# A change to a kernel

A Trainium2 kernel in Tile. Each change is traced through the code before it is run; then its result is given, and at the end why.

## The inputs

From the reference program:

~~~python
D_MODEL = 1024
BATCH = 1
SEQ = 2048
DEPTH = 1
CHUNK = 64
QBLOCK = 128
HEAD_DIM = 64
MIX_WIDTH = D_MODEL
A_HEADS = 4
A_WIDTH = A_HEADS * 2 * HEAD_DIM
B_HEADS = 8
B_WIDTH = B_HEADS * HEAD_DIM
IN_WIDTH = 6 * 512
D_FF = ((8 * D_MODEL // 3 + 255) // 256) * 256
PLE_DIM = 256
ROPE_THETA = 10000.0
LN_EPS = 1e-5
DEEPNORM_ALPHA = (2.0 * DEPTH) ** 0.25
DEEPNORM_BETA = (8.0 * DEPTH) ** -0.25
kernel_name = "hymba_diff_stickbreak_deepnorm_encoder"
_first_inputs = setup_inputs
_narrow_inputs = setup_inputs
~~~

The reference program's inputs, by name, type and shape:

~~~text
x: float32 [1, 2048, 1024]
p: float32 [1, 1, 2048, 256]
ln_emb_g: float32 [1024]
ln_emb_b: float32 [1024]
w_in: float32 [1, 1024, 3072]
lam_q1: float32 [1, 64]
lam_k1: float32 [1, 64]
lam_q2: float32 [1, 64]
lam_k2: float32 [1, 64]
subln_g: float32 [1, 128]
w_out: float32 [1, 1024, 1024]
ln1_g: float32 [1, 1024]
ln1_b: float32 [1, 1024]
w_ffn_gate: float32 [1, 1024, 2816]
w_ffn_up: float32 [1, 1024, 2816]
w_ffn_down: float32 [1, 2816, 1024]
ln2_g: float32 [1, 1024]
ln2_b: float32 [1, 1024]
w_ple_gate: float32 [1, 1024, 1024]
b_ple_gate: float32 [1, 1024]
w_ple_proj: float32 [1, 256, 1024]
ln3_g: float32 [1, 1024]
ln3_b: float32 [1, 1024]
~~~

## The kernel

This version passes the check below. Parts that the changes do not touch are left out, as marked.

~~~python
import math
from contextlib import ExitStack
import numpy as np
import concourse.bass as bass
import concourse.tile as tile
from concourse import mybir
from concourse.masks import make_identity
F32 = mybir.dt.float32
F32R = mybir.dt.float32r
BF16 = mybir.dt.bfloat16
AF = mybir.ActivationFunctionType
ALU = mybir.AluOpType
AX = mybir.AxisListType
PSUM = bass.MemoryType.PSUM
DRAM = bass.MemoryType.DRAM
S = 2048
D = 1024
KT = D // 128
FF = 2816
NF = FF // 128
PLE = 256
TG = 512
NTG = S // TG
EPS = 1e-5
ALPHA = 2.0 ** 0.25
NEG = -1e30
LAM_INIT = 0.8 - 0.6 * math.exp(-0.3 * 0)
RS = 2.0 ** -11
PE = mybir.EngineType.PE
SHARE, SLACK, NCH, WB = 1.6, 1.5, 9, 2.0
class Ring:
    def __init__(self, *pools):
        self.slots = [p for p, n in pools for _ in range(n)]
        self.sizes = dict((id(p), n) for p, n in pools)
        self.i = 0
    def tile(self, shape, dtype, name, tag):
        p = self.slots[self.i % len(self.slots)]
        self.i += 1
        return p.tile(shape, dtype, name=name, tag=tag, bufs=self.sizes[id(p)])
def trunk(tc, ctx, a, out):
    nc = tc.nc
    vec, act, pe, pool, sync = nc.vector, nc.scalar, nc.tensor, nc.gpsimd, nc.sync
    def f(t):
        return t.bitcast(F32)
    const = ctx.enter_context(tc.tile_pool(name="const", bufs=1))
    dram = ctx.enter_context(tc.tile_pool(name="scratch", bufs=1, space=DRAM))
    h0_d = dram.tile([S, D], F32, name="h0_d")
    qA_d = dram.tile([8, 2, 64, S], F32, name="qA_d")
    kA_d = dram.tile([8, 2, 64, S], F32, name="kA_d")
    qB_d = dram.tile([8, 2, 64, S], F32, name="qB_d")
    kB_d = dram.tile([8, 2, 64, S], F32, name="kB_d")
    vA_d = dram.tile([S, 4, 2, 128], F32, name="vA_d")
    vB_d = dram.tile([S, 8, 2, 64], F32, name="vB_d")
    mix_d = dram.tile([KT, 128, S], F32, name="mix_d")
    hT_d = dram.tile([NTG - 1, KT, 128, 2, TG], F32, name="hT_d")
    ident = const.tile([128, 128], F32, name="ident")
    make_identity(nc, ident)
    identb = const.tile([128, 128], BF16, name="identb")
    vec.tensor_copy(identb, ident)
    maskA = const.tile([128, 64], BF16, name="maskA")
    pool.memset(maskA, 0.0)
    pool.memset(maskA[0:64], NEG)
    maskB = const.tile([128, 128], BF16, name="maskB")
# ... lines 64 to 66 left out
    mhalf = const.tile([128, 4], F32, name="mhalf")
    pool.memset(mhalf, -0.5)
    epst = const.tile([128, 1], F32, name="epst")
    pool.memset(epst, EPS)
    ones = const.tile([128, 1], F32, name="ones")
    pool.memset(ones, 1.0)
    neglam = const.tile([128, 1], F32, name="neglam")
    gs2 = const.tile([128, 1], F32, name="gs2")
    with tc.tile_pool(name="lamp", bufs=1) as lp:
        lam = lp.tile([128, 4, 64], F32, name="lam")
        for j, n in enumerate(("lam_q1", "lam_k1", "lam_q2", "lam_k2")):
            sync.dma_start(out=lam[:, j], in_=a[n].to_broadcast([128, 64]))
        pr = lp.tile([128, 2, 64], F32, name="pr")
        vec.tensor_tensor(out=pr, in0=lam[:, 0:4:2], in1=lam[:, 1:4:2], op=ALU.mult)
        sm = lp.tile([128, 2], F32, name="sm")
        vec.tensor_reduce(out=sm, in_=pr, axis=AX.X, op=ALU.add)
        ee = lp.tile([128, 2], F32, name="ee")
        act.activation(out=ee, in_=sm, func=AF.Exp)
        vec.tensor_tensor(out=neglam, in0=ee[:, 1:2], in1=ee[:, 0:1], op=ALU.subtract)
        vec.tensor_scalar(out=neglam, in0=neglam, scalar1=-LAM_INIT, scalar2=None, op0=ALU.add)
        gcol = lp.tile([128, 1], F32, name="gcol")
        sync.dma_start(out=gcol, in_=a["subln_g"])
        vec.tensor_scalar(out=gs2, in0=gcol, scalar1=(1.0 - LAM_INIT) * RS, scalar2=None, op0=ALU.mult)
    def mm3(ps, lh, ll, rh, rl, first, last):
        pe.matmul(ps, lh, rh, start=first, stop=False)
        pe.matmul(ps, lh, rl, start=False, stop=False)
        pe.matmul(ps, ll, rh, start=False, stop=last)
    def split(src, hi, lo, lo_eng=None, scale=None, early=0):
        if early:
            with tc.high_priority(early):
                return split(src, hi, lo, lo_eng, scale)
        if scale is None:
            act.activation(out=hi, in_=src, func=AF.Copy)
            (lo_eng or vec).tensor_tensor(out=lo, in0=src, in1=f(hi), op=ALU.subtract)
        else:
            act.activation(out=hi, in_=src, func=AF.Copy, scale=scale)
            (lo_eng or vec).scalar_tensor_tensor(out=lo, in0=src, scalar=scale, in1=f(hi),
                                                 op0=ALU.mult, op1=ALU.subtract)
    def load_gb(gp, *names):
        res = []
        for name in names:
            hs = []
            for i in range(2):
                t = gp.tile([128, 512], F32, name="gb", tag="gb")
                sync.dma_start(out=t, in_=a[name][:, 512 * i:512 * i + 512].to_broadcast([128, 512]))
                hs.append(t)
            res.append(hs)
        return res
    def layer_norm(sp, src, dst, g, b):
        st = sp.tile([128, 2, 6], F32, name="st", tag="st")
        for j in range(2):
            vec.bn_stats(out=st[:, j], in_=src[:, 512 * j:512 * j + 512])
        mv = sp.tile([128, 2], F32, name="mv", tag="mv")
        vec.bn_aggr(out=mv, in_=st)
        rstd = sp.tile([128, 2], F32, name="rstd", tag="rstd")
        pool.tensor_tensor(out=rstd[:, 1:2], in0=mv[:, 1:2], in1=epst, op=ALU.add)
        pool.tensor_tensor(out=rstd[:, 0:1], in0=rstd[:, 1:2], in1=mhalf[:, 0:1], op=ALU.pow)
        hs = [slice(0, 512), slice(512, 1024)]
        for j in range(2):
            vec.scalar_tensor_tensor(out=src[:, hs[j]], in0=src[:, hs[j]], scalar=mv[:, 0:1], in1=g[j],
                                     op0=ALU.subtract, op1=ALU.mult)
        for j in range(2):
            vec.scalar_tensor_tensor(out=dst[:, hs[j]], in0=src[:, hs[j]], scalar=rstd[:, 0:1], in1=b[j],
                                     op0=ALU.mult, op1=ALU.add)
    def to_T(tp, tag, hp, src_tiles, res):
        for k in range(KT):
            ps = tp.tile([128, TG], F32, name="ps", tag=tag)
            for j in range(4):
                pe.transpose(ps[:, 128 * j:128 * j + 128], src_tiles[j][:, 128 * k:128 * k + 128], ident)
            t = hp.tile([128, 2, TG], F32R, name="hT", tag="hT")
            split(ps, t[:, 0], t[:, 1])
            res.append(t)
            yield 0.44
    def load_w(wp, src, tag="w"):
        n = list(src.shape[1:])
        raw = rp.tile([128] + n, F32, name="raw", tag="raw")
        sync.dma_start(out=raw, in_=src)
        w = wp.tile([128, 2] + n, F32R, name="w", tag=tag)
        split(raw, w[:, 0], w[:, 1], lo_eng=pool)
        return w
    def drain(g):
        for _ in g:
            pass
    def merge(*streams):
        drain(merged(*streams))
    def merged(*streams):
        st = [[x[0], float(x[1]), 0.0, x[2] if len(x) > 2 else 0.0] for x in streams]
        while st:
            s = min(st, key=lambda s: s[3] + (1 - s[3]) * s[2] / s[1])
            try:
                cost = next(s[0])
                s[2] += cost
                yield cost
            except StopIteration:
                st.remove(s)
    def traced(since):
        res = []
        for i in reversed(nc.cur_bb.bb.instructions):
            if i.engine == PE:
                if i.name == since:
                    break
                res.append(i)
        return res
    def last_pe():
        return next(i.name for i in reversed(nc.cur_bb.bb.instructions) if i.engine == PE)
    class Pace:
        def __init__(self, share, slack):
            self.share, self.slack = share, slack
            self.lead, self.end = [], 0.0
            self.at, self.n = 0.0, 0
        def leading(self, g, weight=1.0):
            for c in g:
                self.end += weight * c
                self.lead.append((self.end, last_pe()))
        def fill(self, g, ahead=False):
            last = last_pe()
            for c in g:
                pos = self.share * (self.at - self.slack)
                new = traced(last)
                last = new[0].name if new else last
                while self.n < len(self.lead) - 1 and self.lead[self.n + 1][0] <= pos:
                    self.n += 1
                if pos > 0:
                    for i in new:
                        tc.add_manual_dep(i, self.lead[self.n][1], mybir.DependencyInfo(
                            mybir.DependencyClass.NoSync, mybir.DependencyReason.DATA), reason="Pace")
                self.at += c
                if ahead and pos > self.end:
                    break
    def w_cols(wp, w0, n, tag="w"):
        if n == 512:
            return [load_w(wp, a["w_in"][128 * k:128 * k + 128, w0:w0 + n], tag) for k in range(KT)]
        ws = [load_w(wp, a["w_in"][256 * k:256 * k + 256, w0:w0 + n].rearrange("(r p) c -> p r c", p=128), tag)
              for k in range(KT // 2)]
        return [w[:, :, r] for w in ws for r in range(2)]
    def project(c, hT, tg, wp, op, pp, js=None, ws=None):
        c0 = tg * TG
        if c in (0, 1):
            cs = op.tile([128, 2, TG], F32, name="cs", tag="cs", bufs=1)
# ... lines 206 to 208 left out
            for j in js:
                ws = ws or w_cols(wp, 512 * c + 256 * j, 256)
                ps = []
                for hf in range(2):
                    p_ = pp.tile([128, TG], F32, name="pj", tag="pj")
# ... lines 214 to 219 left out
                t = [op.tile([128, 2, TG], F32, name=f"rt{i}", tag="hl") for i in range(2)]
# ... lines 221 to 225 left out
                for hf in range(2):
                    hl = op.tile([128, 2, TG], F32R, name="hl", tag="hl")
# ... lines 228 to 232 left out
        if c in (3, 4):
            dst = qB_d if c == 3 else kB_d
            for j in range(2):
                ws = w_cols(wp, 512 * c + 256 * j, 256)
                for m in range(2 * j, 2 * j + 2):
                    p_ = pp.tile([128, TG], F32, name="pj", tag="pj")
# ... lines 239 to 243 left out
                    hl = op.tile([128, 2, TG], F32R, name="hl", tag="hl")
# ... lines 245 to 249 left out
        for i in range(512 // n):
            if n == 256:
                ws = w_cols(wp, 512 * c + n * i, n)
            for j in range(4):
                p_ = pp.tile([128, n], F32, name="pj", tag="pj")
# ... lines 255 to 259 left out
                hl = op.tile([128, nh, 2, hd], F32R, name="hl", tag="hl")
                split(p_.rearrange("p (h e) -> p h e", h=nh), hl[:, :, 0], hl[:, :, 1])
                sync.dma_start(out=dst[c0 + t0:c0 + t0 + 128, 4 * i:4 * i + 4], in_=f(hl))
    def stage_embed(hp, op, pp2):
        with ExitStack() as es:
            pl = lambda n, bufs, **kw: es.enter_context(
                tc.tile_pool(name=n, bufs=bufs, reuse_waits="tile", side="right", **kw))
# ... lines 267 to 270 left out
            def embed(tg):
                tiles = []
                for j in range(4):
                    r0 = tg * TG + j * 128
                    ht = xp.tile([128, D], F32, name="ht", tag="ht")
                    sync.dma_start(out=ht, in_=a["x"][r0:r0 + 128])
                    if not gb:
                        gb.extend(load_gb(gp, "ln_emb_g", "ln_emb_b"))
                    layer_norm(sp, ht, ht, *gb)
                    sync.dma_start(out=h0_d[r0:r0 + 128], in_=ht)
                    tiles.append(ht)
                return tiles
            wres = {}
            def chunks(tg, hT, cs):
                for c in cs:
                    if c not in wres:
                        wres[c] = w_cols(w1 if c == 2 else w4, 512 * c, 512 if c == 2 else 256, f"w{c}")
                    yield from project(c, hT, tg, None, op, pp, (0,), wres[c])
            def turn(tg, tiles, hT):
                yield from to_T(tp, "tp", hp, tiles, hT)
                for k in range(KT):
                    if tg:
                        sync.dma_start(out=hT_d[tg - 1, k], in_=f(hT[k]))
# ... lines 294 to 306 left out
    QG = 256
    HP = 200
    def heads_a(seq, kv, st, kp, ep, wp, sp, op, sc, tp, vp):
        for h, qg in seq:
            box = []
            cs = 4 * (qg * 2 + 1.5) * 128 * 2 / 2400 + 0.2
            gens = [(scores_a(h, qg, *kv[h], box, kp, ep, sp, sc), cs)]
            if st["pend"] is not None:
                gens.append(st["pend"])
            if st["tail"] is not None:
                gens.append((tail_a(*st["tail"], sp, op, tp), 1.0, 0.05))
            yield from merged(*gens)
            st["tail"], st["nt"] = st["nt"], []
            st["pend"] = (sums_a(h, qg, box, st["nt"], wp, op, tp, vp), (qg + 1) * 1.07, 0.25)
    def heads_end(st, sp, op, tp):
        yield from merged(st["pend"], (tail_a(*st["tail"], sp, op, tp), 1.0, 0.05))
        yield from tail_a(*st["nt"], sp, op, tp)
    def scores_a(h, qg, kts, vts, box, kp, ep, sp, sc):
        q0 = qg * QG
        kb = q0 // 512
        if vts[kb] is None:
            for m in range(2):
                kt = kp.tile([128, 512], F32R, name="kt", tag="kt", bufs=12)
# ... lines 330 to 332 left out
            vt = kp.tile([128, 4, 2, 128], F32R, name="vt", tag="vt", bufs=6)
# ... lines 334 to 337 left out
        for m in range(2):
            qt = kp.tile([128, 2, QG], F32R, name="qt", tag="qt", bufs=4)
# ... lines 340 to 343 left out
        ws = []
        l0s = sp.tile([128, 2], F32, name="l0s", tag="l0s")
        for t in range(2):
            nk = q0 + 128 * (t + 1)
            es_, ls = [], []
            for m in range(2):
                e = [ep.tile([128, 1024], F32, name=f"e{m}", tag=f"e{m}", bufs=8 if m == 0 else 4)
# ... lines 351 to 353 left out
                mx = sp.tile([128, 4], F32, name="mx", tag="mx")
                for i, (k0, w) in enumerate(parts):
                    ps = sc.tile([128, 512], F32, name="ps", tag="sc")
# ... lines 357 to 366 left out
                l = sp.tile([128, 3], F32, name="l", tag="l")
# ... lines 368 to 379 left out
            r = sp.tile([128, 1], F32, name="r", tag="r")
# ... lines 381 to 390 left out
    def sums_a(h, qg, box, tail, wp, op, tp, vp):
        q0 = qg * QG
        ws, l0s, vts = box
        av = vp.tile([128, QG], F32, name="av", tag="av")
        last = q0 // 128 + 1
        def turned(i):
            ps = tp.tile([128, 2, QG], F32, name="pt", tag="tp")
            wt = wp.tile([128, 2, 2, QG], F32R, name="wt", tag="wt", bufs=3)
            for u in range(2):
                for j in range(2):
                    if i + u <= q0 // 128 + j:
                        pe.transpose(ps[:, u, 128 * j:128 * j + 128],
                                     ws[j][(i + u) // 8][:, 128 * ((i + u) % 8):128 * ((i + u) % 8) + 128], ident)
            if i + 1 < last:
                split(ps, wt[:, 0], wt[:, 1], early=HP)
            else:
                split(ps[:, 0], wt[:, 0, 0], wt[:, 1, 0], early=HP)
                split(ps[:, 1, 128:], wt[:, 0, 1, 128:], wt[:, 1, 1, 128:], early=HP)
            return wt
# ... lines 410 to 424 left out
        y = op.tile([128, QG], F32, name="y", tag="y", bufs=2)
        act.activation(out=y, in_=av, func=AF.Copy)
        sq = op.tile([128, QG], F32, name="sq", tag="sq", bufs=1)
        act.activation(out=sq, in_=av, func=AF.Square, scale=RS)
        tail.extend((h, q0, y, sq, l0s))
    def tail_a(h, q0, y, sq, l0s, sp, op, tp):
        ss = tp.tile([128, 2], F32, name="ss", tag="tp")
        for t in range(2):
            pe.matmul(ss[:, t:t + 1], sq[:, 128 * t:128 * t + 128], ones, start=True, stop=True)
        le = sp.tile([128, 2], F32, name="le", tag="le", bufs=2)
        vec.scalar_tensor_tensor(out=le, in0=l0s, scalar=EPS, in1=l0s, op0=ALU.mult, op1=ALU.mult)
        den = sp.tile([128, 2], F32, name="den", tag="den", bufs=2)
        vec.scalar_tensor_tensor(out=den, in0=ss, scalar=1.0 / 128.0, in1=le, op0=ALU.mult, op1=ALU.add)
        rst = sp.tile([128, 2], F32, name="rst", tag="rst", bufs=2)
        pool.tensor_tensor(out=rst, in0=den, in1=mhalf[:, 0:2], op=ALU.pow)
        yield 0.5
        rb = tp.tile([128, QG], F32, name="rb", tag="tp")
        for t in range(2):
            pe.transpose(rb[:, 128 * t:128 * t + 128], rst[:, t:t + 1].to_broadcast([128, 128]), ident)
        vec.scalar_tensor_tensor(out=y, in0=y, scalar=gs2, in1=rb, op0=ALU.mult, op1=ALU.mult)
# ... lines 445 to 447 left out
    def group_b(tg, ep, oms, sp, kp, wp, op, sc, tp, vp):
# ... lines 449 to 451 left out
        def scores(blk, u):
            h, c, sub = blk
            if sub == 0 and u == 0:
                if c == tg:
                    qt = kp.tile([128, 2, TG], F32R, name="qt", tag="qt", bufs=2)
# ... lines 457 to 459 left out
                    cy = sp.tile([128, 4], F32, name="cy", tag="cy") if tg else None
                    st["q"] = qt, cy
                kt = kp.tile([128, 512], F32R, name="kt", tag="kt", bufs=2)
                sync.dma_start(out=f(kt), in_=kB_d[h, :, :, 512 * c:512 * c + 512].rearrange("s d t -> (s d) t"))
                vt = kp.tile([128, 4, 2, 64], F32R, name="vt", tag="vt", bufs=3)
# ... lines 465 to 471 left out
            diag = c == tg
            w = 128 * (t + 1) if diag else 512
            ps = sc.tile([128, 512], F32, name="ps", tag="sc")
            pe.matmul(ps[:, :w], qt[:, 0, 128 * t:128 * t + 128], kt[:, :w], start=True, stop=False)
            pe.matmul(ps[:, :w], qt[:, 1, 128 * t:128 * t + 128], kt[:, :w], start=False, stop=not diag)
            if diag:
# ... lines 478 to 480 left out
            be = ep.tile([128, 512], F32, name="be", tag="be", bufs=6)
            pr = ep.tile([128, 513], F32, name="pr", tag="pr", bufs=2)
# ... lines 483 to 492 left out
        def turned(blk, p):
            h, c, sub = blk
            ws, vt = st[blk]
            pt = tp.tile([128, 2, 256], F32, name="pt", tag="tp")
            wt = wp.tile([128, 2, 2, 256], F32R, name="wt", tag="wt")
            cut = c == tg and p == sub
            for u in range(2):
                for j in range(u if cut else 0, 2):
                    i = 2 * p + u
                    pe.transpose(pt[:, u, 128 * j:128 * j + 128], ws[j][:, 128 * i:128 * i + 128], ident)
            if cut:
                split(pt[:, 0], wt[:, 0, 0], wt[:, 1, 0])
                split(pt[:, 1, 128:], wt[:, 0, 1, 128:], wt[:, 1, 1, 128:])
            else:
                split(pt, wt[:, 0], wt[:, 1])
            return wt, cut
        def sums(blk, p, wt, cut):
            h, c, sub = blk
            vt = st[blk][1]
            if c == tg and sub == 0 and p == 0:
                st["av"] = vp.tile([128, TG], F32, name="av", tag="av")
# ... lines 514 to 521 left out
        def pairs(blk):
            return blk[2] + 1 if blk[1] == tg else 2
        def finish(h):
            av = st["av"]
            y = op.tile([64, TG], F32, name="yb", tag="y")
            act.activation(out=y, in_=av[64:128], func=AF.Copy)
            mo = op.tile([64, TG], F32, name="mob", tag="mo")
            vec.tensor_tensor(out=mo, in0=av[0:64], in1=y, op=ALU.add)
            r0 = 64 * (h % 2)
            sync.dma_start(out=mix_d[4 + h // 2, r0:r0 + 64, q0:q0 + TG], in_=mo)
        steps = [(blk, p) for blk in blocks for p in range(pairs(blk))]
        after = dict(zip(blocks, blocks[1:]))
# ... lines 534 to 551 left out
    def cost_b(tg):
        n = 8 * (tg * 4 * 512 + 1280)
        return n * 2 / 2400 + 8 * (tg * 4 + 3) * 0.87
    def dense(b_of, fill, hp, wp, acc, early, tk, gp, sp, hx):
        hp0 = hp
        hp = Ring((hx, 4), (hp0, 8))
        with ExitStack() as es:
            pl = lambda n, bufs, **kw: es.enter_context(tc.tile_pool(name=n, bufs=bufs, reuse_waits="tile", **kw))
            def mixT(tg):
                res = []
                for k in range(KT):
                    raw = rp.tile([128, TG], F32, name="mraw", tag="raw")
                    sync.dma_start(out=raw, in_=mix_d[k, :, tg * TG:tg * TG + TG])
                    t = hp.tile([128, 2, TG], F32R, name="mT", tag="hT")
                    split(raw, t[:, 0], t[:, 1])
                    res.append(t)
                return res
            def part(lhs, ws, j):
                ps = acc.tile([128, 512], F32, name="acc", tag="pj")
                n = len(ws)
                for i in range(n):
                    l = lhs[i]
                    mm3(ps, l[:, 0, 128 * j:128 * j + 128], l[:, 1, 128 * j:128 * j + 128],
                        ws[i][:, 0], ws[i][:, 1], i == 0, i == n - 1)
                    yield 0.65
                return ps
            def w_tiles(name, ks, fh):
                return [load_w(wp, a[name][128 * k:128 * k + 128, 512 * fh:512 * fh + 512]) for k in ks]
            def add_to(s, ps, first):
                if first:
                    vec.scalar_tensor_tensor(out=s, in0=s, scalar=ALPHA, in1=ps, op0=ALU.mult, op1=ALU.add)
                else:
                    vec.tensor_tensor(out=s, in0=s, in1=ps, op=ALU.add)
            def out_proj(tg, ht, mT):
                load_h0(tg, ht)
                for p in range(2):
                    yield from out_part(p, ht, mT)
                drain(norm(ht, "ln1"))
            def load_h0(tg, ht):
                for j in range(4):
                    t = tk.tile([128, D], F32, name="tok", tag="tok")
                    r0 = tg * TG + 128 * j
                    sync.dma_start(out=t, in_=h0_d[r0:r0 + 128])
                    ht.append(t)
            def out_both(ht, mT):
                for p in range(2):
                    yield from out_part(p, ht, mT)
            def out_part(p, ht, mT):
                ks = range(4 * p, 4 * p + 4)
                for fh in range(2):
                    ws = w_tiles("w_out", ks, fh)
                    for j in range(4):
                        ps = yield from part([mT[k] for k in ks], ws, j)
                        add_to(ht[j][:, 512 * fh:512 * fh + 512], ps, p == 0)
            def norm(ht, name):
                g, b = load_gb(gp, name + "_g", name + "_b")
                for j in range(4):
                    layer_norm(sp, ht[j], ht[j], g, b)
                    yield 1.0
            def normed_T(ht, name, hT):
                yield from norm(ht, name)
                yield 2.0
                yield from to_T(acc, "pj", hp, ht, hT)
            def gate_up(m, hT):
                pss = []
                for name in ("w_ffn_gate", "w_ffn_up"):
                    ps = gu.tile([128, TG], F32, name="gu", tag="gu")
                    for kh in range(2):
                        raw = w1.tile([128, 4, 128], F32, name="w1r", tag="w1r", bufs=2)
                        sync.dma_start(out=raw, in_=a[name][m, :, 4 * kh:4 * kh + 4])
                        w = w1.tile([128, 2, 4, 128], F32R, name="w1", tag="w1")
                        split(raw, w[:, 0], w[:, 1], lo_eng=pool)
                        for k in range(4):
                            kk = 4 * kh + k
                            mm3(ps, w[:, 0, k], w[:, 1, k], hT[kk][:, 0], hT[kk][:, 1], kk == 0, kk == KT - 1)
                            yield 0.65
                    pss.append(ps)
                sg = op.tile([128, TG], F32, name="sg", tag="sg")
                act.activation(out=sg, in_=pss[0], func=AF.Sigmoid)
                vec.tensor_tensor(out=sg, in0=sg, in1=pss[0], op=ALU.mult)
                vec.tensor_tensor(out=sg, in0=sg, in1=pss[1], op=ALU.mult)
                ft = fp.tile([128, 2, TG], F32R, name="ft", tag="ft")
                split(sg, ft[:, 0], ft[:, 1])
                return ft
            PF = 3
            parts = [list(range(m, min(m + PF, NF))) for m in range(0, NF, PF)]
            def ffn(h1, hT, fts, p0, p1):
                for p, ms in list(enumerate(parts))[p0:p1]:
                    for m in ms + [ms[-1] + 1]:
                        if m < NF and m not in fts:
                            fts[m] = yield from gate_up(m, hT)
                    for fh in range(2):
                        ws = w_tiles("w_ffn_down", ms, fh)
                        for j in range(4):
                            ps = yield from part([fts[m] for m in ms], ws, j)
                            add_to(h1[j][:, 512 * fh:512 * fh + 512], ps, p == 0)
            def embedded(tg, use):
                pT = []
                for k in range(2):
                    raw = rp.tile([128, TG], F32, name="praw", tag="raw")
                    sync.dma_start(out=raw, in_=a["pT"][128 * k:128 * k + 128, tg * TG:tg * TG + TG])
                    t = hp.tile([128, 2, TG], F32R, name="pT", tag="hT")
                    split(raw, t[:, 0], t[:, 1])
                    pT.append(t)
                for fh in range(2):
                    ws = w_tiles("w_ple_proj", range(2), fh)
                    for j in range(4):
                        ps = yield from part(pT, ws, j)
                        use(j, slice(512 * fh, 512 * fh + 512), ps)
            def ple(tg, h2, hT, es_=None):
                bg, = load_gb(gp, "b_ple_gate")
                gts = [fp.tile([128, D], F32, name="gt", tag="ft") for _ in range(4)]
                def gated(j, fs, e):
                    vec.tensor_tensor(out=gts[j][:, fs], in0=gts[j][:, fs], in1=e, op=ALU.mult)
                    add_to(h2[j][:, fs], gts[j][:, fs], True)
                for p in range(2):
                    ks = range(4 * p, 4 * p + 4)
                    for fh in range(2):
                        fs = slice(512 * fh, 512 * fh + 512)
                        ws = w_tiles("w_ple_gate", ks, fh)
                        for j in range(4):
                            ps = yield from part([hT[k] for k in ks], ws, j)
                            vec.tensor_tensor(out=gts[j][:, fs], in0=gts[j][:, fs] if p else bg[fh], in1=ps,
                                              op=ALU.add)
                            if p:
                                act.activation(out=gts[j][:, fs], in_=gts[j][:, fs], func=AF.Sigmoid)
                                if es_:
                                    gated(j, fs, es_[j][:, fs])
                if not es_:
                    yield from embedded(tg, gated)
                drain(norm(h2, "ln3"))
                for j in range(4):
                    r0 = tg * TG + 128 * j
                    sync.dma_start(out=out[r0:r0 + 128], in_=h2[j])
            h1, hT = [], []
            drain(out_proj(0, h1, mixT(0)))
# ... lines 688 to 691 left out
            gu = pl("d_gu", 2, space=PSUM)
            drain(to_T(acc, "pj", hp, h1, hT))
            for tg in range(1, NTG):
                drain(b_of(tg))
            for tg in range(NTG):
                more = tg + 1 < NTG
                drain(ffn(h1, hT, {}, 0, len(parts)))
                h2, h1, h2T, hT = h1, [], [], []
                if more:
                    mT = mixT(tg + 1)
                    load_h0(tg + 1, h1)
                    merge((out_both(h1, mT), 41.6), (normed_T(h2, "ln2", h2T), 9.5))
                    merge((ple(tg, h2, h2T), 52.0), (normed_T(h1, "ln1", hT), 9.5))
                else:
                    es_ = [tk.tile([128, D], F32, name="e", tag="tok") for _ in range(4)]
                    def keep(j, fs, ps):
                        act.activation(out=es_[j][:, fs], in_=ps, func=AF.Copy)
                    drain(norm(h2, "ln2"))
                    drain(embedded(tg, keep))
                    drain(to_T(acc, "pj", hp, h2, h2T))
                    drain(ple(tg, h2, h2T, es_))
    with ExitStack() as pes:
        def pools(es, side="left"):
            return lambda n, bufs, **kw: es.enter_context(
                tc.tile_pool(name=n, bufs=bufs, reuse_waits="tile", side=side, **kw))
        pl, early = pools(pes), ExitStack()
        rp, wpa, hp = pl("raw", 3), pl("wa", 5), pl("hT", 8)
        pp = pl("pj", 2, space=PSUM)
        wpb, op = pools(early)("wb", 2), pools(early)("p_o", 4)
        wp = Ring((wpa, 5), (wpb, 2))
        hT = stage_embed(hp, op, pp)
        def load_hT(tg):
            res = []
            for k in range(KT):
                t = hp.tile([128, 2, TG], F32R, name="hTq", tag="hT")
                sync.dma_start(out=f(t), in_=hT_d[tg - 1, k])
                res.append(t)
            return res
        def filler(tg, cs, hT=None):
            hT = hT or load_hT(tg)
            for c in cs:
                yield from project(c, hT, tg, wp, op, pp, (1,))
        drain(filler(0, (3, 4, 5, 0, 1), hT))
        with ExitStack() as es:
# ... lines 736 to 738 left out
            def b_pools(es, name):
                pl = pools(es, "right")
                kp, ep, ap_, sp, aop, cp = (pl(name + n, b) for n, b in
                                            (("k", 2), ("e", 1), ("w", 2), ("s", 3), ("o", 1), ("c", 1)))
                oms = []
                for i in range(2):
                    om = cp.tile([128, 513], F32, name=f"om{i}")
                    pool.memset(om[:, 512:513], 1.0)
                    oms.append(om)
                return lambda tg, sc, tp, vp: group_b(tg, ep, oms, sp, kp, ap_, aop, sc, tp, vp)
            items = [(tg, (0, 1)) for tg in range(1, NTG)] + [(tg, (c,)) for tg in range(1, NTG) for c in (3, 4, 5)]
            done = []
            def fill():
                hT = {}
                for tg, cs in items[:3 + NCH]:
                    if tg not in hT:
                        hT = {tg: load_hT(tg)}
                    yield from filler(tg, cs, hT[tg])
                    done.append(tg)
            pace, fg = Pace(SHARE, SLACK), fill()
            with ExitStack() as bes:
                pace.leading(b_pools(bes, "b0")(0, sc, tp, vp), WB)
# ... lines 761 to 778 left out
        rest = [filler(tg, cs) for tg, cs in items[3 + NCH:]]
        with ExitStack() as es:
            pl = pools(es, "right")
            tk, gp, sp, hx = pl("d_t", 8), pl("d_g", 4), pl("d_s", 4), pl("d_h", 4)
            sc, tp, vp = pl("b_sc", 2, space=PSUM), pl("b_tp", 1, space=PSUM), pl("b_vp", 1, space=PSUM)
            gb = b_pools(es, "b")
            dense(lambda tg: gb(tg, sc, tp, vp), (c for g in rest for c in g), hp, wp, pp, early, tk, gp, sp, hx)
_ORDER = ["x", "pT", "ln_emb_g", "ln_emb_b", "w_in", "cos", "sin", "lam_q1", "lam_k1", "lam_q2", "lam_k2",
          "subln_g", "w_out", "ln1_g", "ln1_b", "w_ffn_gate", "w_ffn_up", "w_ffn_down", "ln2_g", "ln2_b",
          "w_ple_gate", "b_ple_gate", "w_ple_proj", "ln3_g", "ln3_b"]
def layout(inputs):
# ... lines 790 to 798 left out
    parts = []
# ... lines 800 to 807 left out
    o["cos"] = np.tile(np.cos(ang), (4, 1))
    o["sin"] = np.tile(np.sin(ang), (4, 1))
# ... lines 810 to 814 left out
def kernel(**inputs):
# ... lines 816 to 820 left out
    for name, v in lay.items():
        arrays[f"in_{name}_dram"] = v
        aps[name] = nc.dram_tensor(f"in_{name}_dram", v.shape, mybir.dt.from_np(v.dtype), kind="ExternalInput").ap()
    out = nc.dram_tensor("out_0_dram", (S, D), F32, kind="ExternalOutput").ap()
# ... lines 825 to 829 left out
~~~

## The check

Each version is built for the chip and then run in the instruction-level simulator with its race detector on. The run must end, and the outputs must be finite and agree with the reference within bounds. A version can fail by a data race, a semaphore race, a deadlock, NaN or inf, wrong values, a read of memory that it has not written, or a refusal by the build. The simulator fills memory that was never written with NaN and refuses most reads of bytes that still belong to an earlier tile. Tile gives a tile its slot at its first write; tiles of one tag take their slots in the order in which the code first writes them, while other ready work may be reordered; a deadlock over slots is found when the kernel is built. The race detector takes semaphore waits and drains, with what follows from them, as order. Queue order serves between TensorE's matmuls and transposes, except in the row-tile case below; on another engine it does not order a compute instruction's write after an earlier compute instruction's read, whatever the distance. It also counts as data races, when nothing orders them, two engines on one PSUM bank and 32-partition quadrant, reads included; two matmuls from different row tiles of one tiling mode into one bank and quadrant; and two Pool instructions in which different Q7 cores both read or both write the same 16 partitions, the cores being counted from each operand's start partition. A wait on an engine's compute instruction covers its earlier compute instructions. Most reads of SBUF or PSUM bytes last written under another tensor's name are refused, padding included.

## Change 1, to the kernel above

~~~diff
--- before.py
+++ after.py
@@ -445,7 +445,7 @@
         sync.dma_start(out=mix_d[h, :, q0:q0 + QG], in_=y)
         yield 0.4
     rot = [0]
-    def group_b(tg, ep, oms, sp, kp, wp, op, sc, tp, vp):
+    def group_b(tg, ep, oms, sp, kp, wp, op, sc, tp, vp, tags):
         q0 = tg * TG
         blocks = [(h, c, sub) for h in range(8) for c in range(tg, -1, -1) for sub in range(2)]
         st = {}
@@ -471,7 +471,7 @@
             t = 2 * sub + u
             diag = c == tg
             w = 128 * (t + 1) if diag else 512
-            ps = sc.tile([128, 512], F32, name="ps", tag="sc")
+            ps = sc.tile([128, 512], F32, name="ps", tag=tags[0])
             pe.matmul(ps[:, :w], qt[:, 0, 128 * t:128 * t + 128], kt[:, :w], start=True, stop=False)
             pe.matmul(ps[:, :w], qt[:, 1, 128 * t:128 * t + 128], kt[:, :w], start=False, stop=not diag)
             if diag:
@@ -493,7 +493,7 @@
         def turned(blk, p):
             h, c, sub = blk
             ws, vt = st[blk]
-            pt = tp.tile([128, 2, 256], F32, name="pt", tag="tp")
+            pt = tp.tile([128, 2, 256], F32, name="pt", tag=tags[1])
             wt = wp.tile([128, 2, 2, 256], F32R, name="wt", tag="wt")
             cut = c == tg and p == sub
             for u in range(2):
@@ -552,70 +552,77 @@
     def cost_b(tg):
         n = 8 * (tg * 4 * 512 + 1280)
         return n * 2 / 2400 + 8 * (tg * 4 + 3) * 0.87
-    def dense(b_of, fill, hp, wp, acc, early, tk, gp, sp, hx):
+    def dense(b_of, bes, fill, hp, wp, acc, gu, turn, early, tk, gp, sp, hx):
         hp0 = hp
         hp = Ring((hx, 4), (hp0, 8))
         with ExitStack() as es:
-            pl = lambda n, bufs, **kw: es.enter_context(tc.tile_pool(name=n, bufs=bufs, reuse_waits="tile", **kw))
-            def mixT(tg):
-                res = []
+            def pl(n, bufs, **kw):
+                return es.enter_context(tc.tile_pool(name=n, bufs=bufs, reuse_waits="tile", **kw))
+            hs = [slice(0, 512), slice(512, 1024)]
+            four = Ring((acc, 2), (gu, 2))
+            def load_mix(tg):
+                ts = []
                 for k in range(KT):
                     raw = rp.tile([128, TG], F32, name="mraw", tag="raw")
                     sync.dma_start(out=raw, in_=mix_d[k, :, tg * TG:tg * TG + TG])
                     t = hp.tile([128, 2, TG], F32R, name="mT", tag="hT")
-                    split(raw, t[:, 0], t[:, 1])
-                    res.append(t)
-                return res
-            def part(lhs, ws, j):
-                ps = acc.tile([128, 512], F32, name="acc", tag="pj")
+                    split(raw, t[:, 0], t[:, 1], lo_eng=pool)
+                    ts.append(t)
+                return lambda k, j, s: ts[k][:, s, 128 * j:128 * j + 128]
+            def turn_rows(src, ts):
+                for i in range(2):
+                    ps = turn.tile([128, 4, 128], F32, name="ps", tag="pj")
+                    for k in range(4):
+                        pe.transpose(ps[:, k], src[:, 512 * i + 128 * k:512 * i + 128 * k + 128], ident)
+                    t = hp.tile([128, 2, 4, 128], F32R, name="rT", tag="hT")
+                    split(ps, t[:, 0], t[:, 1])
+                    ts.append(t)
+            def rows(ts):
+                return lambda k, j, s: ts[2 * j + k // 4][:, s, k % 4]
+            def w_tile(name, k, fh):
+                return load_w(wp, a[name][128 * k:128 * k + 128, hs[fh]])
+            def summed(x, ws, j, banks=None):
+                ps = (banks or acc).tile([128, 512], F32, name="acc", tag="pj")
                 n = len(ws)
-                for i in range(n):
-                    l = lhs[i]
-                    mm3(ps, l[:, 0, 128 * j:128 * j + 128], l[:, 1, 128 * j:128 * j + 128],
-                        ws[i][:, 0], ws[i][:, 1], i == 0, i == n - 1)
-                    yield 0.65
+                for i, w in enumerate(ws):
+                    mm3(ps, x(i, j, 0), x(i, j, 1), w[:, 0], w[:, 1], i == 0, i == n - 1)
                 return ps
-            def w_tiles(name, ks, fh):
-                return [load_w(wp, a[name][128 * k:128 * k + 128, 512 * fh:512 * fh + 512]) for k in ks]
+            def wide(x, name, fh, use):
+                ps = [four.tile([128, 512], F32, name="acc", tag="pj") for _ in range(4)]
+                for k in range(KT):
+                    w = w_tile(name, k, fh)
+                    for j in range(4):
+                        mm3(ps[j], x(k, j, 0), x(k, j, 1), w[:, 0], w[:, 1], k == 0, k == KT - 1)
+                        if k == KT - 1:
+                            use(j, ps[j])
             def add_to(s, ps, first):
                 if first:
                     vec.scalar_tensor_tensor(out=s, in0=s, scalar=ALPHA, in1=ps, op0=ALU.mult, op1=ALU.add)
                 else:
                     vec.tensor_tensor(out=s, in0=s, in1=ps, op=ALU.add)
-            def out_proj(tg, ht, mT):
-                load_h0(tg, ht)
-                for p in range(2):
-                    yield from out_part(p, ht, mT)
-                drain(norm(ht, "ln1"))
-            def load_h0(tg, ht):
+            def load_h0(tg):
+                ht = []
                 for j in range(4):
                     t = tk.tile([128, D], F32, name="tok", tag="tok")
                     r0 = tg * TG + 128 * j
                     sync.dma_start(out=t, in_=h0_d[r0:r0 + 128])
                     ht.append(t)
-            def out_both(ht, mT):
-                for p in range(2):
-                    yield from out_part(p, ht, mT)
-            def out_part(p, ht, mT):
-                ks = range(4 * p, 4 * p + 4)
+                return ht
+            def out_proj(ht, x):
                 for fh in range(2):
-                    ws = w_tiles("w_out", ks, fh)
-                    for j in range(4):
-                        ps = yield from part([mT[k] for k in ks], ws, j)
-                        add_to(ht[j][:, 512 * fh:512 * fh + 512], ps, p == 0)
-            def norm(ht, name):
+                    wide(x, "w_out", fh, lambda j, ps: add_to(ht[j][:, hs[fh]], ps, True))
+            def normed(ht, name, then):
                 g, b = load_gb(gp, name + "_g", name + "_b")
                 for j in range(4):
                     layer_norm(sp, ht[j], ht[j], g, b)
-                    yield 1.0
-            def normed_T(ht, name, hT):
-                yield from norm(ht, name)
-                yield 2.0
-                yield from to_T(acc, "pj", hp, ht, hT)
+                    then(j)
+            def norm1(h1, hT):
+                normed(h1, "ln1", lambda j: None)
+                drain(to_T(turn, "pj", hp, h1, hT))
             def gate_up(m, hT):
                 pss = []
                 for name in ("w_ffn_gate", "w_ffn_up"):
-                    ps = gu.tile([128, TG], F32, name="gu", tag="gu")
+                    ps = gu.tile([128, TG], F32, name="gu", tag="pj")
                     for kh in range(2):
                         raw = w1.tile([128, 4, 128], F32, name="w1r", tag="w1r", bufs=2)
                         sync.dma_start(out=raw, in_=a[name][m, :, 4 * kh:4 * kh + 4])
@@ -624,7 +631,6 @@
                         for k in range(4):
                             kk = 4 * kh + k
                             mm3(ps, w[:, 0, k], w[:, 1, k], hT[kk][:, 0], hT[kk][:, 1], kk == 0, kk == KT - 1)
-                            yield 0.65
                     pss.append(ps)
                 sg = op.tile([128, TG], F32, name="sg", tag="sg")
                 act.activation(out=sg, in_=pss[0], func=AF.Sigmoid)
@@ -633,83 +639,103 @@
                 ft = fp.tile([128, 2, TG], F32R, name="ft", tag="ft")
                 split(sg, ft[:, 0], ft[:, 1])
                 return ft
-            PF = 3
-            parts = [list(range(m, min(m + PF, NF))) for m in range(0, NF, PF)]
-            def ffn(h1, hT, fts, p0, p1):
-                for p, ms in list(enumerate(parts))[p0:p1]:
-                    for m in ms + [ms[-1] + 1]:
-                        if m < NF and m not in fts:
-                            fts[m] = yield from gate_up(m, hT)
-                    for fh in range(2):
-                        ws = w_tiles("w_ffn_down", ms, fh)
+            cuts = [0, 3, 6, 9, 12, 15, 18, 20, NF]
+            def ffn(h1, hT):
+                fts = {}
+                for m0, m1 in zip(cuts, cuts[1:]):
+                    for m in range(m0, min(m1 + 1, NF)):
+                        if m not in fts:
+                            fts[m] = gate_up(m, hT)
+                    def down(ws, fh, j):
+                        ps = summed(lambda i, j, s: fts[m0 + i][:, s, 128 * j:128 * j + 128], ws, j)
+                        add_to(h1[j][:, hs[fh]], ps, m0 == 0)
+                    if m1 < NF:
+                        for fh in range(2):
+                            ws = [w_tile("w_ffn_down", m, fh) for m in range(m0, m1)]
+                            for j in range(4):
+                                down(ws, fh, j)
+                    else:
+                        ws = [[w_tile("w_ffn_down", m, fh) for m in range(m0, m1)] for fh in range(2)]
                         for j in range(4):
-                            ps = yield from part([fts[m] for m in ms], ws, j)
-                            add_to(h1[j][:, 512 * fh:512 * fh + 512], ps, p == 0)
-            def embedded(tg, use):
-                pT = []
+                            for fh in range(2):
+                                down(ws[fh], fh, j)
+            def load_p(tg):
+                ts = []
                 for k in range(2):
                     raw = rp.tile([128, TG], F32, name="praw", tag="raw")
                     sync.dma_start(out=raw, in_=a["pT"][128 * k:128 * k + 128, tg * TG:tg * TG + TG])
                     t = hp.tile([128, 2, TG], F32R, name="pT", tag="hT")
-                    split(raw, t[:, 0], t[:, 1])
-                    pT.append(t)
+                    split(raw, t[:, 0], t[:, 1], lo_eng=pool)
+                    ts.append(t)
+                return lambda k, j, s: ts[k][:, s, 128 * j:128 * j + 128]
+            def store(tg, ht, j):
+                r0 = tg * TG + 128 * j
+                sync.dma_start(out=out[r0:r0 + 128], in_=ht[j])
+            def gate(g, bias, ps):
+                vec.tensor_tensor(out=g, in0=bias, in1=ps, op=ALU.add)
+                act.activation(out=g, in_=g, func=AF.Sigmoid)
+            def gated(h, g, e):
+                vec.tensor_tensor(out=g, in0=g, in1=e, op=ALU.mult)
+                add_to(h, g, True)
+            def ple(tg, h2, x, px):
+                bg, = load_gb(gp, "b_ple_gate")
                 for fh in range(2):
-                    ws = w_tiles("w_ple_proj", range(2), fh)
+                    gt = [fp.tile([128, 2, 512], F32, name="gt", tag="ft") for _ in range(2)]
+                    gs = [gt[j // 2][:, j % 2] for j in range(4)]
+                    wide(x, "w_ple_gate", fh, lambda j, ps: gate(gs[j], bg[fh], ps))
+                    ws = [w_tile("w_ple_proj", k, fh) for k in range(2)]
                     for j in range(4):
-                        ps = yield from part(pT, ws, j)
-                        use(j, slice(512 * fh, 512 * fh + 512), ps)
-            def ple(tg, h2, hT, es_=None):
+                        gated(h2[j][:, hs[fh]], gs[j], summed(px, ws, j))
+                normed(h2, "ln3", lambda j: store(tg, h2, j))
+            def last(tg, h2):
+                h2T = []
+                normed(h2, "ln2", lambda j: turn_rows(h2[j], h2T))
+                es_ = [tk.tile([128, D], F32, name="e", tag="tok") for _ in range(4)]
+                px = load_p(tg)
+                for fh in range(2):
+                    ws = [w_tile("w_ple_proj", k, fh) for k in range(2)]
+                    for j in range(4):
+                        act.activation(out=es_[j][:, hs[fh]], in_=summed(px, ws, j), func=AF.Copy)
                 bg, = load_gb(gp, "b_ple_gate")
-                gts = [fp.tile([128, D], F32, name="gt", tag="ft") for _ in range(4)]
-                def gated(j, fs, e):
-                    vec.tensor_tensor(out=gts[j][:, fs], in0=gts[j][:, fs], in1=e, op=ALU.mult)
-                    add_to(h2[j][:, fs], gts[j][:, fs], True)
-                for p in range(2):
-                    ks = range(4 * p, 4 * p + 4)
+                ws = [[w_tile("w_ple_gate", k, fh) for k in range(KT)] for fh in range(2)]
+                def gates(j):
+                    gt = fp.tile([128, D], F32, name="gt", tag="ft")
                     for fh in range(2):
-                        fs = slice(512 * fh, 512 * fh + 512)
-                        ws = w_tiles("w_ple_gate", ks, fh)
-                        for j in range(4):
-                            ps = yield from part([hT[k] for k in ks], ws, j)
-                            vec.tensor_tensor(out=gts[j][:, fs], in0=gts[j][:, fs] if p else bg[fh], in1=ps,
-                                              op=ALU.add)
-                            if p:
-                                act.activation(out=gts[j][:, fs], in_=gts[j][:, fs], func=AF.Sigmoid)
-                                if es_:
-                                    gated(j, fs, es_[j][:, fs])
-                if not es_:
-                    yield from embedded(tg, gated)
-                drain(norm(h2, "ln3"))
+                        gate(gt[:, hs[fh]], bg[fh], summed(rows(h2T), ws[fh], j))
+                        gated(h2[j][:, hs[fh]], gt[:, hs[fh]], es_[j][:, hs[fh]])
+                g, b = load_gb(gp, "ln3_g", "ln3_b")
                 for j in range(4):
-                    r0 = tg * TG + 128 * j
-                    sync.dma_start(out=out[r0:r0 + 128], in_=h2[j])
-            h1, hT = [], []
-            drain(out_proj(0, h1, mixT(0)))
+                    gates(j)
+                    layer_norm(sp, h2[j], h2[j], g, b)
+                    store(tg, h2, j)
+            h1, hT = load_h0(0), []
+            out_proj(h1, load_mix(0))
+            normed(h1, "ln1", lambda j: None)
             drain(fill)
             early.close()
             wp = Ring((wpa, 5))
             fp, w1, op = pl("d_f", 4), pl("d_w1", 4), pl("d_o", 2)
-            gu = pl("d_gu", 2, space=PSUM)
-            drain(to_T(acc, "pj", hp, h1, hT))
-            for tg in range(1, NTG):
-                drain(b_of(tg))
+            drain(to_T(turn, "pj", hp, h1, hT))
             for tg in range(NTG):
-                more = tg + 1 < NTG
-                drain(ffn(h1, hT, {}, 0, len(parts)))
-                h2, h1, h2T, hT = h1, [], [], []
-                if more:
-                    mT = mixT(tg + 1)
-                    load_h0(tg + 1, h1)
-                    merge((out_both(h1, mT), 41.6), (normed_T(h2, "ln2", h2T), 9.5))
-                    merge((ple(tg, h2, h2T), 52.0), (normed_T(h1, "ln1", hT), 9.5))
+                if tg + 1 < NTG:
+                    drain(b_of(tg + 1))
+                ffn(h1, hT)
+                if tg == NTG - 2:
+                    bes.close()
+                    more = Ring((acc, 2), (pl("d_ps", 4, space=PSUM, side="right"), 4))
+                    wx = pl("d_wx", 11, side="right")
+                    turn, acc, wp = more, more, Ring((wpa, 5), (wx, 11))
+                if tg + 1 < NTG:
+                    h2, h2T = h1, []
+                    x = load_mix(tg + 1)
+                    h1, hT = load_h0(tg + 1), []
+                    normed(h2, "ln2", lambda j: turn_rows(h2[j], h2T))
+                    out_proj(h1, x)
+                    px = load_p(tg)
+                    norm1(h1, hT)
+                    ple(tg, h2, rows(h2T), px)
                 else:
-                    es_ = [tk.tile([128, D], F32, name="e", tag="tok") for _ in range(4)]
-                    def keep(j, fs, ps):
-                        act.activation(out=es_[j][:, fs], in_=ps, func=AF.Copy)
-                    drain(norm(h2, "ln2"))
-                    drain(embedded(tg, keep))
-                    drain(to_T(acc, "pj", hp, h2, h2T))
-                    drain(ple(tg, h2, h2T, es_))
+                    last(tg, h1)
     with ExitStack() as pes:
         def pools(es, side="left"):
             return lambda n, bufs, **kw: es.enter_context(
@@ -745,7 +771,7 @@
                     om = cp.tile([128, 513], F32, name=f"om{i}")
                     pool.memset(om[:, 512:513], 1.0)
                     oms.append(om)
-                return lambda tg, sc, tp, vp: group_b(tg, ep, oms, sp, kp, ap_, aop, sc, tp, vp)
+                return lambda tg, *ps: group_b(tg, ep, oms, sp, kp, ap_, aop, *ps)
             items = [(tg, (0, 1)) for tg in range(1, NTG)] + [(tg, (c,)) for tg in range(1, NTG) for c in (3, 4, 5)]
             done = []
             def fill():
@@ -757,7 +783,7 @@
                     done.append(tg)
             pace, fg = Pace(SHARE, SLACK), fill()
             with ExitStack() as bes:
-                pace.leading(b_pools(bes, "b0")(0, sc, tp, vp), WB)
+                pace.leading(b_pools(bes, "b0")(0, sc, tp, vp, ("sc", "tp")), WB)
             ep, sp = pl("a_e", 1), pl("a_s", 6)
             kv = [([[None] * 4 for _ in range(2)], [None] * 4) for _ in range(4)]
             st = dict(pend=None, tail=None, nt=None)
@@ -780,9 +806,13 @@
         with ExitStack() as es:
             pl = pools(es, "right")
             tk, gp, sp, hx = pl("d_t", 8), pl("d_g", 4), pl("d_s", 4), pl("d_h", 4)
-            sc, tp, vp = pl("b_sc", 2, space=PSUM), pl("b_tp", 1, space=PSUM), pl("b_vp", 1, space=PSUM)
-            gb = b_pools(es, "b")
-            dense(lambda tg: gb(tg, sc, tp, vp), (c for g in rest for c in g), hp, wp, pp, early, tk, gp, sp, hx)
+            gu = pl("gu", 2, space=PSUM)
+            bes = ExitStack()
+            pl = pools(bes, "right")
+            sc, vp = pl("b_sc", 3, space=PSUM), pl("b_vp", 1, space=PSUM)
+            gb = b_pools(bes, "b")
+            dense(lambda tg: gb(tg, sc, sc, vp, ("pj", "pj")), bes, (c for g in rest for c in g), hp, wp, pp, gu, sc, early,
+                  tk, gp, sp, hx)
 _ORDER = ["x", "pT", "ln_emb_g", "ln_emb_b", "w_in", "cos", "sin", "lam_q1", "lam_k1", "lam_q2", "lam_k2",
           "subln_g", "w_out", "ln1_g", "ln1_b", "w_ffn_gate", "w_ffn_up", "w_ffn_down", "ln2_g", "ln2_b",
           "w_ple_gate", "b_ple_gate", "w_ple_proj", "ln3_g", "ln3_b"]
~~~

### Trace

1. Hunks in order.
 - `group_b` gains `tags`; its score and transpose tiles take `tags[0]` and `tags[1]`.
 - `dense` gains `bes`, `gu`, `turn`. `four = Ring((acc, 2), (gu, 2))` spans four banks. Generators become plain calls. `turn_rows` makes `rT` tiles in tag "hT", and `gu` tiles now use tag "pj".
 - The FFN is re-cut by `cuts`; `gt` tiles share tag "ft"; `last` is added.
 - The main loop runs `b_of(tg + 1)` before `ffn`. At `tg == NTG - 2` it closes `bes`, opens `d_ps` (4 banks) and `d_wx` (11 slots), and rebinds `turn, acc, wp`.
 - `b_pools` returns a variadic lambda. The "b0" call passes ("sc", "tp"). The caller opens `gu` 2, `b_sc` 3 and `b_vp` 1.

2. PSUM bank count. `pp` 2, `gu` 2, `b_sc` 3 and `b_vp` 1 make 8, which is all that the Trainium skill's PSUM page gives per partition. After `bes.close()` 4 are freed and `d_ps` takes 4, again 8. `gu` was opened before `bes`, so the right-hand stack closes last-in first-out.

3. Names and shapes. `lambda tg, *ps: group_b(..., aop, *ps)` receives sc, sc, vp, ("pj", "pj"), which matches `sc, tp, vp, tags`. `acc`, `turn` and `wp` are parameters of `dense`, so the rebinding reaches `summed`, `norm1` and `w_tile`. `Ring.tile(shape, dtype, name, tag)` fits every call. `rT` is [128, 2, 4, 128], 4 KiB per partition like `mT`; `gt` is 4 KiB like `ft`. `rows` maps k, j to `ts[2 * j + k // 4][:, s, k % 4]`; `turn_rows` appends i = 0, 1 per j, with column block 512*i + 128*k. The indices agree.

4. FFN cuts. The ranges are 3, 3, 3, 3, 3, 3, 2, 2, ending at 22 = NF. The gate-up for m1 is made one ahead, so at most 4 `ft` tiles live at once, and `d_f` has 4. `down` is used within its own iteration, so its late binding of `m0` is right. The lambdas over `fh` in `out_proj` and `ple` are likewise called at once inside `wide`. This part holds.

5. Accumulation. In `wide` four groups are interleaved, each in its own tile and so its own bank; `k == 0` starts each and `k == KT - 1` stops each. On the PSUM page a `first_mm` clears bits only in its own bank, so the groups do not disturb each other.

6. Slots of tag "hT". `hp = Ring((hx, 4), (hp0, 8))` sends call number n to `hx` when n mod 12 is 0 to 3, otherwise to `hp0`. Calls: `load_mix(0)` 0–7, the first `to_T` 8–15. Each loop trip before the last makes 8 (mix) + 8 (rT) + 2 (pT) + 8 (hT) = 26.
 - tg = 0: mix 16–23, rT 24–31, pT 32–33, hT 34–41.
 - tg = 1: mix 42–49, rT 50–57, pT 58–59, hT 60–67.
 - tg = 2: mix 68–75, rT 76–83.
 The filler's `load_hT` uses the outer pool directly and does not advance the ring.

7. First trip, tg = 0. Mix and rT together need 16 tiles from 12 slots. Mix takes residues 4–11, all 8 of `hp0`; rT[0..3] go to `hx`; rT[4..7] go to `hp0` and wait for mix[0..3] to be released. Those are read by `out_proj`, which is later in the code. Does that lock? The waiting `split` calls hold PSUM tiles from `turn`, which is `b_sc`. `out_proj` accumulates in `four`, in pools `pj` and `gu`, and writes no "hT" tile. Its matmuls are ready work and may go ahead, so mix is released and rT proceeds. Later hT[2..7] wait for rT in the same way, and `ple` takes its banks only from `four` and `acc` and writes no "hT" tile, so it likely finishes. No lock while `turn` and `acc` are disjoint.

8. Middle trip, tg = 1. Mix 42–49 has residues 6–11, 0, 1; rT 50–57 has residues 2–9. In `hp0`, mix[0..5] take six slots, and rT[2..7] (residues 4–9) need six more, so four of them wait. The holders are again in `b_sc`, apart from `four`. It completes as tg = 0 does.

9. The trip with the swap, tg = 2. After `ffn` come `bes.close()` and `more = Ring((acc, 2), (pl("d_ps", ...), 4))`, then `turn, acc, wp = more, more, ...`. Now `turn_rows` takes its transposes from the same `pj` pool that `four` uses, since `four` was built from the old `acc`. Does the wait of step 7 then become a cycle?
 - Mix 68–75: residues 8–11 (`hp0`), then 0–3 (`hx`). So mix[0..3] hold 4 slots of `hp0`.
 - rT 76–83: residues 4–11, all in `hp0`. rT[0..3] take the other 4 slots, free once the previous hT is read by `ffn`. rT[4..7] must wait for mix[0..3].
 - `turn_rows` PSUM tiles from `more`, counter 0: ps0, ps1 in `pj`; ps2–ps5 in `d_ps`; ps6, ps7 in `pj` again.
 ps0 and ps1 are released after their splits into rT[0] and rT[1], so ps6 and ps7 take both `pj` slots when `pe.transpose(ps[:, k], ...)` first writes them.

10. What releases ps6 and ps7? `split(ps, t[:, 0], t[:, 1])` into rT[6] and rT[7], which need `hp0` slots. Tiles of a tag are first written in code order, so rT[4], rT[5] come first, and all four need mix[0..3] released.

11. What releases mix[0..3]? Their last readers are the matmuls of `out_proj`, at k = 0..3 of fh = 1, for j = 0..3. `wide` calls `four.tile` four times per fh, so the ring is at `pj`, `pj`, `gu`, `gu` each time; j = 0 and j = 1 sit in `pj`. These tiles come after ps6 and ps7 in tag "pj" of that pool, and both slots are held by ps6 and ps7.
 The cycle is: ps6/ps7 wait for rT[6..7]; rT waits for mix[0..3]; mix waits for the `w_out` matmuls of j = 0, 1; those wait for a `pj` bank held by ps6/ps7. Reordering other work does not help, since the first writes in one tag follow code order.

12. Could another slot relieve it? `hx` is held by mix[4..7], whose readers are the same matmuls, and rT of this trip goes only to `hp0`. The `d_ps` banks do not serve `four`. `h1` has its own 4 of 8 `tok` slots, and layer norm of h2 waits on nothing here, so ps6 and ps7 do become ready to write. Nothing breaks the cycle.

13. Remaining places. `norm1` at tg = 2 has the same shape: its transposes use `more` and its hT waits on rT, read only in `ple`. `last` allocates 16 `w_ple_gate` tiles, matching the 5 + 11 slots of the new ring. Parts of `group_b` are left out, but the cycle lies wholly in printed lines.

14. Weighing. No earlier race or illegal operand was found, and the slot cycle of steps 9–12 stands on every schedule allowed by tag order. The forecast is that the build stops with a deadlock over slots at tg = 2, between tag "hT" in pool `hT` and tag "pj" in pool `pj`.

Verdict before the run: it deadlocks (chance of passing: 8 in 100).

### Result

The version deadlocked.

~~~text
DeadlockException: Deadlock detected!
Tile w1_29374 (needed by I-29375, InstActivation from kernel.py::99) is waiting for a slot of tag 'w1' (without tag= or offset=, a tile's tag is its name) of pool 'd_w1' (bufs=4); all of that tag's slots are held by w1_29297, w1_29314, w1_29332, w1_29349.
Tile w1r_29407 (needed by I-29408, InstDMACopy from kernel.py::628) is waiting for a slot of tag 'w1r' (without tag= or offset=, a tile's tag is its name) of pool 'd_w1' (bufs=2); all of that tag's slots are held by w1r_29372, w1r_29389.
Tile rT_28381 (needed by I-28382, InstActivation from kernel.py::99) is waiting for a slot of tag 'hT' of pool 'hT' (bufs=8); all of that tag's slots are held by mT_28254, mT_28259, mT_28264, mT_28269, rT_28325, rT_28333, rT_28353, rT_28361.
Tile gb_28838 (needed by I-28839, InstDMACopy from kernel.py::111) is waiting for a slot of tag 'gb' (without tag= or offset=, a tile's tag is its name) of pool 'd_g' (bufs=4); all of that tag's slots are held by gb_28718, gb_28720, gb_28722, gb_28724.
Tile acc_28420 (needed by I-28429, InstMatmult from kernel.py::91) is waiting for a slot of tag 'pj' of pool 'pj' (bufs=2); all of that tag's slots are held by ps_28404, ps_28412.
Tile pT_28710 (needed by I-28711, InstActivation from kernel.py::99) is waiting for a slot of tag 'hT' of pool 'd_h' (bufs=4); all of that tag's slots are held by mT_28274, mT_28279, mT_28284, mT_28289.
Tile raw_28865 (needed by I-28866, InstDMACopy from kernel.py::143) is waiting for a slot of tag 'raw' (without tag= or offset=, a tile's tag is its name) of pool 'raw' (bufs=3); all of that tag's slots are held by praw_28708, praw_28713, raw_28848.
Tile w_28850 (needed by I-28851, InstActivation from kernel.py::99) is waiting for a slot of tag 'w' (without tag= or offset=, a tile's tag is its name) of pool 'wa' (bufs=5); all of that tag's slots are held by w_28426, w_28443, w_28460, w_28477, w_28494.
[cut]
~~~

## Trying a fix

Steps 9 to 12 found this fault. acc_28420 is the out_proj bank that waits in pj behind ps_28404 and ps_28412; rT_28381 waits for mT_28254 to mT_28269, which that out_proj must still read. Other printed waits follow; the message is cut after w_28850.

~~~diff
--- before.py
+++ after.py
@@ -723,7 +723,7 @@
                 if tg == NTG - 2:
                     bes.close()
-                    more = Ring((acc, 2), (pl("d_ps", 4, space=PSUM, side="right"), 4))
+                    turn = pl("d_ps", 4, space=PSUM, side="right")
                     wx = pl("d_wx", 11, side="right")
-                    turn, acc, wp = more, more, Ring((wpa, 5), (wx, 11))
+                    wp = Ring((wpa, 5), (wx, 11))
                 if tg + 1 < NTG:
                     h2, h2T = h1, []
@@ -735,4 +735,7 @@
                     norm1(h1, hT)
                     ple(tg, h2, rows(h2T), px)
+                    if tg == NTG - 2:
+                        more = Ring((acc, 2), (turn, 4))
+                        turn, acc = more, more
                 else:
                     last(tg, h1)
~~~

At tg = 2 transposes hold only d_ps, while out_proj and ple accumulate in pj and gu, as in earlier trips. The six-bank ring starts after ple, so no summed tile in ple stands behind norm1's waiting transposes. Its users in the last trip need slots that earlier reads free. PSUM stays at eight banks. The remaining risks are SBUF space for 11 d_wx slots and the first completed run of last, where ln3 must wait for bg's gb slots. Chance of passing: 82 in 100.

The patched version passed the check.

The run confirms that the build orders every slot wait and that the outputs agree; the patched version was not run on a chip. It cures the fault. It gives up the six-bank ring in the tg = 2 trip and keeps it afterwards; `d_wx` serves from `bes.close()` on, as in the change. "At tg = 2 transposes hold only d_ps" is true after `bes.close()`; before it, `b_of(3)` transposes in `b_sc`. The hunk after `ple` was not tested alone.

## Why change 1 failed

The rule comes from the check's text: tiles of one tag are first written in code order, and a deadlock over slots is found when the kernel is built. A PSUM tag therefore locks when all its slots in a pool are held by tiles whose release waits on SBUF slots that only a later tile of the same tag and pool can free. In earlier trips `turn` was `b_sc`, apart from both pools of `four`, and that protected these lines.

On a chip. The build stops while the instructions are being ordered, so no program exists and nothing reaches a chip.

The trace in hindsight. Steps 9 to 11 decided it, and their recount of the ring agrees with the holders printed.

The matmul that stops, I-28429, likely belongs to the first `wide` call, before the fh = 1 readers that step 11 names as last.

Step 13's second lock in `norm1` was not run separately. The patched version lacks it: during tg = 2 `turn` shares no pool with `four` or with `acc`, and the shared ring is made only after `ple`. Step 13 also noted the left-out parts of `group_b`; nothing rested on them.

To carry over. When a change points transposes at a pool that a later accumulation also uses, follow the slots both ways: check whether the transposes' output tiles wait on tiles that only the later accumulation frees.
